# A change to a kernel

A Trainium2 kernel in Tile. Each change is traced through the code before it is run; then its result is given, and at the end why.

## The inputs

From the reference program:

~~~python
D_MODEL = 1024
BATCH = 1
SEQ = 256
DEPTH = 2
N_HEADS = 8
N_KV_HEADS = 2
HEAD_DIM = 64
Q_PER_KV = N_HEADS // N_KV_HEADS
ATTN_WIDTH = N_HEADS * HEAD_DIM
KV_WIDTH = N_KV_HEADS * HEAD_DIM
N_BRANCH = 3
CMP_LEN = 32
CMP_STRIDE = 16
CMP_HIDDEN = 128
SEL_LEN = 64
SEL_TOPK = 16
N_LOCAL_SEL = 2
WINDOW = 512
Q_BLOCK = 64
CONV_WIDTH = D_MODEL // 2
CONV_KERNEL = 31
MIX_WIDTH = ATTN_WIDTH + CONV_WIDTH
IN_WIDTH = ATTN_WIDTH + 6 * KV_WIDTH + N_HEADS * N_BRANCH + 2 * CONV_WIDTH
ROPE_THETA = 500000.0
ROPE_DIM = HEAD_DIM // 4
D_FF = 7 * D_MODEL // 2
N_EXPERTS = 8
TOP_K = 2
MOE_BLOCK = 128
EPS = 1e-6
kernel_name = "hybrid_nsa_conformer_moe"
_drawn_inputs = setup_inputs
def setup_inputs(seed: int = 0) -> dict:
    key = jax.random.key(seed)
    keys = list(jax.random.split(key, 32))
    def nrm(i, shape, scale):
        return scale * jax.random.normal(keys[i], shape, jnp.float32)
    n_dense = (DEPTH + 1) // 2
    n_moe = DEPTH // 2
    x = nrm(0, (BATCH, SEQ, D_MODEL), 1.0)
    offsets = jax.random.randint(keys[1], (BATCH, 1), 0, 2048, dtype=jnp.int32)
    positions = offsets + jnp.arange(SEQ, dtype=jnp.int32)[None, :]
    return {
        "x": x,
        "positions": positions,
        "attn_norm_g": 1.0 + nrm(2, (DEPTH, D_MODEL), 0.02),
        "ffn_norm_g": 1.0 + nrm(3, (DEPTH, D_MODEL), 0.02),
        "w_in": nrm(4, (DEPTH, D_MODEL, IN_WIDTH), D_MODEL ** -0.5),
        "w_out": nrm(5, (DEPTH, MIX_WIDTH, D_MODEL), MIX_WIDTH ** -0.5),
        "q_norm_g": 1.0 + nrm(6, (DEPTH, HEAD_DIM), 0.02),
        "k_norm_g": 1.0 + nrm(7, (DEPTH, N_BRANCH, HEAD_DIM), 0.02),
        "cmp_pos_k": nrm(8, (DEPTH, CMP_LEN, HEAD_DIM), 0.1),
        "cmp_w1_k": nrm(9, (DEPTH, CMP_LEN * HEAD_DIM, CMP_HIDDEN), (CMP_LEN * HEAD_DIM) ** -0.5),
        "cmp_w2_k": nrm(10, (DEPTH, CMP_HIDDEN, HEAD_DIM), CMP_HIDDEN ** -0.5),
        "cmp_pos_v": nrm(11, (DEPTH, CMP_LEN, HEAD_DIM), 0.1),
        "cmp_w1_v": nrm(12, (DEPTH, CMP_LEN * HEAD_DIM, CMP_HIDDEN), (CMP_LEN * HEAD_DIM) ** -0.5),
        "cmp_w2_v": nrm(13, (DEPTH, CMP_HIDDEN, HEAD_DIM), CMP_HIDDEN ** -0.5),
        "conv_w": nrm(14, (DEPTH, CONV_KERNEL, CONV_WIDTH), CONV_KERNEL ** -0.5),
        "conv_b": nrm(15, (DEPTH, CONV_WIDTH), 0.02),
        "conv_ln_g": 1.0 + nrm(16, (DEPTH, CONV_WIDTH), 0.02),
        "conv_ln_b": nrm(17, (DEPTH, CONV_WIDTH), 0.02),
        "ffn_w_gate": nrm(18, (n_dense, D_MODEL, D_FF), D_MODEL ** -0.5),
        "ffn_w_up": nrm(19, (n_dense, D_MODEL, D_FF), D_MODEL ** -0.5),
        "ffn_w_down": nrm(20, (n_dense, D_FF, D_MODEL), D_FF ** -0.5),
        "moe_router": nrm(21, (n_moe, D_MODEL, N_EXPERTS), D_MODEL ** -0.5),
        "moe_w_gate": nrm(22, (n_moe, N_EXPERTS, D_MODEL, D_FF), D_MODEL ** -0.5),
        "moe_w_up": nrm(23, (n_moe, N_EXPERTS, D_MODEL, D_FF), D_MODEL ** -0.5),
        "moe_w_down": nrm(24, (n_moe, N_EXPERTS, D_FF, D_MODEL), D_FF ** -0.5),
    }
def setup_inputs(seed=0):
    import zlib
    import numpy as np
    out = dict(_drawn_inputs(seed))
    spreads = {}
    factors = {'q_norm_g': 5.735, 'k_norm_g': 4.23, 'cmp_pos_k': 7.492, 'conv_ln_b': 3.154}
    for name, (base, spread) in spreads.items():
        noise = np.random.default_rng([zlib.crc32(name.encode()), seed]).standard_normal(out[name].shape)
        drawn = base * np.exp(spread * noise) if base else spread * noise
        out[name] = jnp.asarray(drawn.astype(out[name].dtype))
    for name, factor in factors.items():
        out[name] = (out[name] * factor).astype(out[name].dtype)
    return out
~~~

## The kernel

This version passes the check below. Parts that the changes do not touch are left out, as marked.

~~~python
import math
from contextlib import ExitStack
import numpy as np
import concourse.bass as bass
import concourse.tile as tile
from concourse import mybir
from concourse.bass import ds
from concourse._compat import with_exitstack
F32 = mybir.dt.float32
F32R = mybir.dt.float32r
I32 = mybir.dt.int32
BF16 = mybir.dt.bfloat16
# ... lines 13 to 29 left out
NE = 8
# ... lines 31 to 61 left out
def trunk(ctx: ExitStack, tc: tile.TileContext, x, positions, attn_norm_g, ffn_norm_g, w_in, w_out,
# ... lines 63 to 69 left out
    rawp = ctx.enter_context(tc.tile_pool(name="rawp", bufs=RAW))
    wp = ctx.enter_context(tc.tile_pool(name="wp", bufs=WB))
# ... lines 72 to 76 left out
    pacc = ctx.enter_context(tc.tile_pool(name="pacc", bufs=2, space=PSUM))
# ... lines 78 to 84 left out
        return pacc.tile([P, 2, 512], F32, name=name, tag="acc")
    def w_rows(w, k0, nk, c0, ncol):
        return w[k0 * P:(k0 + nk) * P, c0:c0 + ncol].rearrange("(k p) c -> p k c", p=P)
    def in_items(layer):
        w = w_in[layer]
        its = [(w_rows(w, 0, DK, 512, 256), DK, 256)]
# ... lines 91 to 96 left out
        parts = {"ph0": cmp1, "kv": rows(768), "uA": conv_in(0), "uB": conv_in(1), "kvc": its, "gt": []}
        its = rows(0)
        for name in dict.fromkeys(SEQ.split()):
            its += parts.get(name, [])
        return its + [(w_rows(w_out[layer], kk * 2, 2, 0, D), 2, D) for kk in range(4)]
    def mix_items(wg, wu, wd, fc):
        its = []
# ... lines 104 to 126 left out
    class Stream:
        def __init__(self):
            self.raws, self.parts, self.loaded, self.freed, self.split = {}, [], 0, 0, 0
# ... lines 130 to 133 left out
                r = rawp.tile([P, 2048], F32, name="raw").rearrange("p (a n) -> p a n", a=na)
# ... lines 135 to 147 left out
        def convert(self, upto):
            while self.split < min(upto, 2 * len(self.order[0])):
# ... lines 150 to 156 left out
                h = wp.tile([P, per, nn], F32R, name="wh", tag="wh")
# ... lines 158 to 160 left out
                self.parts += [(self.split, h[:, a], lo[:, a]) for a in range(per)]
# ... lines 162 to 164 left out
        def take(self, ahead=WB):
            if not self.parts:
                self.convert(self.split + 1)
            g, h, lo = self.parts.pop(0)
# ... lines 169 to 385 left out
    for layer in range(DEPTH):
        phase = ExitStack()
        act = phase.enter_context(tc.tile_pool(name="attn", bufs=1))
        sm = phase.enter_context(tc.tile_pool(name="attn_sm", bufs=2))
# ... lines 390 to 410 left out
        def q_head(k):
            ws.append(stream.take(0))
# ... lines 413 to 513 left out
        for pair in range(2):
            nd = NDT[pair]
            ng = nd + NPT[pair]
            vs.append([lambda c=c, j=j: tap_v(c, j) for j in range(nd) for c in (2 * pair, 2 * pair + 1)])
            ps.append([lambda pair=pair, j=j, nd=nd, ng=ng: tap_p(pair, j, j == nd, j == ng - 1)
                       for j in range(nd, ng)])
            gs.append([lambda c=c, j=j, ng=ng: tap_g(c, j, j == ng) for j in range(ng, CONV_K)
# ... lines 521 to 815 left out
        def out_mm(w, kf, b):
            if len(pout) == b:
                pout.append(acc_bank("pout"))
# ... lines 819 to 874 left out
        sm = phase.enter_context(tc.tile_pool(name="mixer_sm", bufs=2))
# ... lines 876 to 894 left out
        if layer % 2 == 0:
# ... lines 896 to 915 left out
            def ffn_in(fc, beside=None):
                banks = []
                for bank in (bank_a, bank_b):
# ... lines 919 to 927 left out
                    banks.append(pbk)
# ... lines 929 to 936 left out
            def ffn_first():
                pg = [bank_a("pgt") for _ in range(NB)]
                ws = []
                def head(k):
                    ws.append(stream.take(0))
# ... lines 942 to 949 left out
                for k in range(DK):
                    w = stream.take()
                    for b in range(NB):
                        token_mm(pu[b], w, b, k)
                        if k < 1:
                            sgs.append(sm.tile([P, 512], F32, name="sgt", tag="sg"))
# ... lines 956 to 1031 left out
        slot = act.tile([P, NB, NE], F32, name="slot")
        nc.vector.scalar_tensor_tensor(slot.rearrange("p b e -> p (b e)"), ppos[:, :2 * NE], 1.0,
                                       sel.rearrange("p b e -> p (b e)"), op0=ALU.add, op1=ALU.mult)
        nc.vector.tensor_scalar(slot, slot, 1.0, None, op0=ALU.subtract)
# ... lines 1036 to 1117 left out
        def moe_in(e, fc, beside):
# ... lines 1119 to 1122 left out
            for bank in (bank_a, bank_b):
                pg = bank("pg")
                for k in range(DK):
# ... lines 1126 to 1133 left out
                    if k % 4 == 1 and spread:
                        spread.pop(0)()
                if (e, fc) == (0, 0) and bank is bank_a:
                    slot_scale()
                pgu.append(pg)
            for j in range(2 if last else 1):
                fs = slice(j * 256, (j + 1) * 256) if last else slice(0, 512)
                nc.vector.scalar_tensor_tensor(sg[:, fs], pgu[1][:, fs], srs[e], sg[:, fs],
                                               op0=ALU.mult, op1=ALU.mult)
            return sg
        def moe_tr(e, fc, sg):
            fh = mx2.tile([P, 4, P], F32R, name="fh")
            fl = mx2.tile([P, 4, P], F32R, name="fl")
            if (e, fc) == (NE - 1, 6):
                for j in range(2):
                    pt = bank_a("pt").rearrange("p (k t) -> p k t", k=4)[:, :2]
                    for k in range(2):
                        nc.tensor.transpose(pt[:, k], sg[:, (2 * j + k) * P:(2 * j + k + 1) * P], ident)
                    evac_split(fh[:, 2 * j:2 * j + 2], fl[:, 2 * j:2 * j + 2], pt)
                    stream.more()
            else:
                transpose_split(sg, fh, fl, bank_a)
            hid[e, fc] = fh, fl
        def moe_out(e, fc, amid=None):
            fh, fl = hid.pop((e, fc))
            if fc == 0:
                pds[e] = [acc_bank("pd")[:, 0] for _ in range(2)] if e == NE - 1 else acc_bank("pd")
            pd = pds[e] if e == NE - 1 else [pds[e][:, n] for n in range(2)]
            def mm(w, k, n):
                ns = slice(n * 512, (n + 1) * 512)
                mm3(pd[n], fh[:, k], fl[:, k], w[0][:, ns], w[1][:, ns], fc == 0 and k == 0, fc == 6 and k == 3)
            if (e, fc) != (NE - 1, 6):
                for k in range(4):
                    w = stream.take()
                    if amid and k == 2:
                        amid()
                    for n in range(2):
                        mm(w, k, n)
                if fc == 6:
                    scaled(e, 0)
                    scaled(e, 1)
            else:
                ws = stream.take_group(4)
                for n in range(2):
                    for k in range(3):
                        mm(ws[k], k, n)
                for n in range(2):
                    mm(ws[3], 3, n)
                    scaled(e, n)
        ohTs, ys, pcs = {}, {}, {}
        def turn_one_hot(e):
            pt = bank_b("poh").rearrange("p (b t) -> p b t", b=4)
            for b in range(NB):
                nc.tensor.transpose(pt[:, b], ohs[e // 2].bitcast(F32)[:, b, e % 2], ident)
            ohTs[e] = sm.tile([P, NB, P], F32R, name="ohT")
            nc.scalar.copy(ohTs[e], pt[:, :NB])
        def scaled(e, n):
            if n == 0:
                ys[e] = [nsm.tile([P, D], F32R, name=name, tag="xn") for name in ("yh", "yl")]
            yh, yl = [y[:, n * 512:(n + 1) * 512] for y in ys[e]]
            pd = pds[e][n] if e == NE - 1 else pds[e][:, n]
            nc.scalar.activation(yh, pd, AF.Copy, scale=sgate[e])
            nc.vector.scalar_tensor_tensor(yl, pd, sgate[e], yh.bitcast(F32),
                                           op0=ALU.mult, op1=ALU.subtract)
        def combine(e, n, b):
            ns = slice(n * 512, (n + 1) * 512)
            yh, yl = [y[:, ns] for y in ys[e]]
            if e == NE - 1:
                pc = bank_b("pcomb")
            else:
                if (n, b) == (0, 0):
                    pcs[e] = acc_bank("pcomb")
                pc = pcs[e][:, b]
            nc.tensor.matmul(pc, ohTs[e][:, b], yh, start=True, stop=False)
            nc.tensor.matmul(pc, ohTs[e][:, b], yl, start=False, stop=True)
            nc.vector.tensor_tensor(xt[:, b, ns], xt[:, b, ns], pc, op=ALU.add)
            if e == NE - 1:
                nc.sync.dma_start(out[0, b * P:(b + 1) * P, ns], xt[:, b, ns])
        prev = None
        beside, spread = [], []
        parts = [(n, b) for n in range(2) for b in range(NB)]
# ... lines 1215 to 1221 stand in the diff
                if fc == 2 and e % 2 == 1 and e + 1 < NE:
                    beside += gather((e + 1) // 2, (bank_b, bank_b))
                if fc == 4 and (e == 0 or e % 2 == 1 and e + 1 < NE):
                    beside += slot_values((e + 1) // 2)
                if fc == 5:
                    beside += [lambda e=e: turn_one_hot(e)]
                if down_first(layer, NE - 1 - e, fc):
                    moe_out(*prev)
                    sg = moe_in(e, fc, beside)
                    moe_tr(e, fc, sg)
                else:
                    sg = moe_in(e, fc, beside)
                    if prev is not None:
                        moe_out(*prev, lambda: moe_tr(e, fc, sg))
                    else:
                        beside += [lambda: None, lambda e=e, fc=fc, sg=sg: moe_tr(e, fc, sg)]
                run_side(2)
                prev = e, fc
        moe_out(*prev)
        for n, b in parts:
            combine(NE - 1, n, b)
        manual.close()
        n_over = nc.values_load(ostat_i[0:1, 3:4], min_val=0, max_val=3)
        def raw_tile(src, shape):
            r = rawp.tile([P, 2048], F32, name="raw").rearrange("p (a n) -> p a n", a=shape[0])
            nc.sync.dma_start(r, src)
            return r
        with tc.For_i(0, n_over) as j:
            e = nc.values_load(ostat_i[0:1, ds(j, 1)], engines=[mybir.EngineType.SP], min_val=0, max_val=NE - 1)
            io = sm.tile([P, P], F32, name="io", tag="gt", bufs=1)
            nc.vector.tensor_scalar(io, iot, float(P), None, op0=ALU.add)
            og = sm.tile([P, NB, 2], F32, name="og")
            nc.vector.tensor_copy(og[:, :, 0], ogate[:, :, ds(j, 1)].rearrange("p b o -> p (b o)"))
            nc.vector.tensor_copy(og[:, :, 1], rs)
            o2h = sm.tile([P, NB, 2, P], F32R, name="o2h", tag="oh")[:, :, 0]
            for b in range(NB):
                nc.vector.tensor_scalar(o2h[:, b], io, oslot[:, b, ds(j, 1)], None, op0=ALU.is_equal)
            o2f = o2h.bitcast(F32)
            pog = bank_b("pog")
            pot = bank_a("pot").rearrange("p (b t) -> p b t", b=4)
            for b in range(NB):
                nc.tensor.matmul(pog[:, :2], o2f[:, b], og[:, b], start=(b == 0), stop=(b == NB - 1))
                nc.tensor.transpose(pot[:, b], o2f[:, b], ident)
            og2 = sm.tile([P, 2], F32, name="og2")
            nc.vector.tensor_copy(og2, pog[:, :2])
            oT = sm.tile([P, NB, P], F32, name="oT", tag="ohT")
            nc.vector.tensor_copy(oT, pot[:, :NB])
            xo = act2.tile([P, DK, P], F32, name="xo", tag="actH")
            for k in range(0, DK, 4):
                px = bank_b("px").rearrange("p (k s) -> p k s", k=4)
                for kk in range(4):
                    for m, src in enumerate((hH, hL)):
                        for b in range(NB):
                            nc.tensor.matmul(px[:, kk], src[:, b, (k + kk) * P:(k + kk + 1) * P], o2h[:, b],
                                             start=(m == 0 and b == 0), stop=(m == 1 and b == NB - 1))
                nc.vector.tensor_tensor(xo[:, k:k + 4], px, gT[:, k:k + 4, None].to_broadcast([P, 4, P]), op=ALU.mult)
            pd = acc_bank("pd")
            for fc in range(7):
                pgu = []
                for w in (moe_w_gate, moe_w_up):
                    pg = (bank_a if w is moe_w_gate else bank_b)("pg")
                    for kk in range(2):
                        wr = raw_tile(w[i][ds(e, 1), kk * 512:(kk + 1) * 512, fc * 512:(fc + 1) * 512]
                                         .rearrange("o (k p) c -> p (o k) c", p=P), (4, 512))
                        for k in range(4):
                            kf = kk * 4 + k
                            nc.tensor.matmul(pg, xo[:, kf], wr[:, k], start=(kf == 0), stop=(kf == DK - 1))
                    pgu.append(pg)
                sg = sm.tile([P, 512], F32, name="sgm", bufs=2)
                nc.scalar.activation(sg, pgu[0], AF.Silu, scale=og2[:, 1:2])
                nc.vector.scalar_tensor_tensor(sg, pgu[1], og2[:, 1:2], sg, op0=ALU.mult, op1=ALU.mult)
                pt = bank_a("pt").rearrange("p (k t) -> p k t", k=4)
                for k in range(4):
                    nc.tensor.transpose(pt[:, k], sg[:, k * P:(k + 1) * P], ident)
                fo = mx2.tile([P, 4, P], F32, name="fo", tag="fh")
                nc.vector.tensor_copy(fo, pt)
                for kk in range(2):
                    wr = raw_tile(moe_w_down[i][ds(e, 1), fc * 512 + kk * 256:fc * 512 + kk * 256 + 256]
                                     .rearrange("o (k p) c -> p (o k) c", p=P), (2, D))
                    for k in range(2):
# ... lines 1302 to 1318 left out
def kernel(**inputs):
# ... lines 1320 to 1326 left out
    for name in _INS:
        a = _np.ascontiguousarray(inputs[name])
        arrays[f"in_{name}_dram"] = a
        args.append(nc.dram_tensor(f"in_{name}_dram", a.shape, _mybir.dt.from_np(a.dtype), kind="ExternalInput").ap())
    for i, (shape, dtype) in enumerate(_OUTS):
        dt = _mybir.dt.from_np(_np.dtype(dtype))
        args.append(nc.dram_tensor(f"out_{i}_dram", shape, dt, kind="ExternalOutput").ap())
# ... lines 1334 to 1337 left out
~~~

## The check

Each version is built for the chip and then run in the instruction-level simulator with its race detector on. The run must end, and the outputs must be finite and agree with the reference within bounds. A version can fail by a data race, a semaphore race, a deadlock, NaN or inf, wrong values, a read of memory that it has not written, or a refusal by the build. The simulator fills memory that was never written with NaN and refuses most reads of bytes that still belong to an earlier tile. Tile gives a tile its slot at its first write; tiles of one tag take their slots in the order in which the code first writes them, while other ready work may be reordered; a deadlock over slots is found when the kernel is built.

## Change 1, to the kernel above

~~~diff
--- before.py
+++ after.py
@@ -1215,7 +1215,10 @@
         for e in range(NE):
             for fc in range(7):
                 if fc == 1 and e:
-                    spread += [lambda e=e, n=n, b=b: combine(e - 1, n, b) for n, b in parts]
+                    for n, b in parts:
+                        if e < NE - 1:
+                            spread.append(lambda: None)
+                        spread.append(lambda e=e, n=n, b=b: combine(e - 1, n, b))
                 if fc == 1 and e % 2 == 1 and e + 1 < NE:
                     one_hot(e + 1)
                     one_hot(e + 2)
~~~

### Trace

1. The diff has one hunk, in the expert loop at `fc == 1 and e`. The single `spread += [...]` of four `combine(e - 1, n, b)` lambdas becomes a loop over `parts`. It places a `lambda: None` before each combine when `e < NE - 1`. No tile, tag, shape or index is added. What moves is when the `combine` matmuls, the `xt` adds and the `pcs` allocation (tag `acc`, pool `pacc`, bufs=2) are issued.

2. Bindings. `parts` is `[(0,0),(0,1),(1,0),(1,1)]` if NB is 2 (SEQ 256 over 128 partitions). The new lambda binds `e=e, n=n, b=b` as defaults, so there is no late capture. The loop names `n, b` are rebound later by `for n, b in parts`, which is harmless. The dummy takes no arguments, as `spread.pop(0)()` requires.

3. Are all entries consumed? `moe_in` walks `for bank in (bank_a, bank_b)` and `for k in range(DK)`, with DK = 1024/128 = 8. The pop fires at k = 1 and k = 5 in each bank, so four times per call. For e = 1: eight entries enter at fc = 1. Call (1,1) pops None, (0,0), None, (0,1); call (1,2) pops None, (1,0), None, (1,1). The list is empty before (1,3). For e = 4 and e = 6 the same holds. For e = 7 only four entries enter, all popped in (7,1). Every combine runs exactly once, in order.

4. Is the `pcs` handle valid? `if (n, b) == (0, 0): pcs[e] = acc_bank("pcomb")` still runs first. The later three read `pcs[0]` under the same key. Its shape `[P, 2, 512]` gives each `b` one 2 KiB bank. Combine (1,0) reuses bank b=0 after (0,0) has been read by the `xt` add; it opens with `start=True`, which clears and overwrites. That write after a read is tracked by Tile, as with the former spacing.

5. Can the two `acc` slots deadlock? Without `down_first`, the order around e = 1 is: pd0 last read by `scaled(0, 0)` and `scaled(0, 1)`, called at the end of `moe_out(0, 6)` in iteration (1,0). Then pcomb0 is first written in `moe_in(1,1)`. Then `moe_out(1,0)` makes pd1. Pd0 holds slot 0, pcomb0 slot 1, pd1 slot 0 again. Pcomb0 now lives until the last add in (1,2). Pd1 needs only pd0's slot, whose reads do not depend on the delayed combines. In (1,2) no printed line asks for a third: `moe_out(1,1)` reuses `pds[1]`, and gather is handed `bank_b`. Pcomb1 comes in (2,1), well after (1,2).

6. The same with `down_first` true at (1,1): pd1 is written first, into slot 1, and pcomb0 then takes pd0's slot. Both live through (1,2); again two tiles, no third. The body of `down_first` is left out, but both orders close here.

7. What of the last expert, whose `moe_out(7,0)` asks for two `acc_bank("pd")` tiles? Both slots must be free. It runs in iteration (7,1); pcomb6 must be entirely read by then. Since `e < NE - 1` is false for e = 7, no dummies enter, and all four pops finish inside `moe_in(7,1)`, ahead of `moe_out(7,0)` on the ordinary branch. Were dummies present, pcomb6 would still be waiting for (7,2) while pd7 needed its slot; the condition excludes this.

8. Do the longer-lived sources survive? `ys[0]` (tag `xn`) is written in (1,0), now read until (1,2); the next `scaled` pair comes in (2,0). `ohTs[0]` was turned in the (0,5) work; the next `ohT` is queued at (1,5). `sgate` is read by `scaled`, not by combine. In between, `one_hot` runs at fc = 1 and gather starts at fc = 2 for odd e. Their bodies are left out; the printed call passes gather only `bank_b`.

9. `xt` is read and written by the adds. For expert 7 the output DMAs come after its own combines, long after expert 6's adds. The sums keep their expert order per `(n, b)`, so rounding is unchanged.

10. Nothing found fails. The riskiest access is pcomb's longer hold on an `acc` slot into fc = 2; steps 5 to 7 close it by two live tiles at most and by the `e < NE - 1` exemption. A remaining doubt is an unseen `acc` or `xn` user in gather or one_hot. The forecast is a pass.

Verdict before the run: it passes the check (chance of passing: 90 in 100).

### Result

The version passed the check. It also gave the right result on a Trainium2 chip.

## Why change 1 passed

A near version deadlocked:

~~~text
DeadlockException: Deadlock detected!
Tile pd_13599 (needed by I-13607, InstMatmult from kernel.py::226) is waiting for a slot of tag 'acc' of pool 'pacc' (bufs=2); all of that tag's slots are held by pcomb_13532, pd_13598.
Tile wh_13612 (needed by I-13614, InstTensorCopy from kernel.py::159) is waiting for a slot of tag 'wh' (without tag= or offset=, a tile's tag is its name) of pool 'wp' (bufs=4); all of that tag's slots are held by wh_13562, wh_13572, wh_13587, wh_13600.
[cut]
~~~

From that version to this one:

~~~diff
--- before.py
+++ after.py
@@ -1216,5 +1216,8 @@
             for fc in range(7):
                 if fc == 1 and e:
-                    spread += [f for n, b in parts for f in (lambda: None, lambda e=e, n=n, b=b: combine(e - 1, n, b))]
+                    for n, b in parts:
+                        if e < NE - 1:
+                            spread.append(lambda: None)
+                        spread.append(lambda e=e, n=n, b=b: combine(e - 1, n, b))
                 if fc == 1 and e % 2 == 1 and e + 1 < NE:
                     one_hot(e + 1)
~~~

The delicate place is the changeover to the last expert in pool `pacc`, tag `acc`, which has bufs=2. Every earlier expert takes one accumulator, `acc_bank("pd")`; expert 7 takes two, through `[acc_bank("pd")[:, 0] for _ in range(2)]`. Before `moe_out(7, 0)`, `pcomb` for expert 6 must therefore have been read for the last time.

`moe_in` pops `spread` at k = 1 and 5 of two banks, four times a call. Because of `if e < NE - 1`, expert 7 queues four entries. All four combines are issued in `moe_in(7, 1)`, and both slots can become free. Experts 1 to 6 queue eight entries at fc 1, popped over fc 1 and 2, where one `pd` beside `pcomb` fills two slots and no printed line asks for a third.

The near version padded expert 7 too. Two combines were then left for `moe_in(7, 2)`, behind `moe_out(7, 0)`. Its message matches: `pcomb_13532` and `pd_13598` hold both slots, and `pd_13599` waits. That these are expert 6's `pcomb` and expert 7's pair is likely, since the message prints no expert. The full `wh` tag is likely the back-up behind that stall. The rule of two slots comes from the code's `bufs=2` and the message; that matmuls start and complete in program order comes from the Trainium skill's TensorE page.

The trace in hindsight. The forecast was right. Step 7 decided it: two `pd` tiles for expert 7, four undelayed pops in `moe_in(7, 1)`, and the exemption that prevents `pcomb` from lasting into fc 2. It also predicted the deadlock that the near version's message shows. Step 3's counts hold: 2 banks times 2 pops give 4 a call, so 8 entries take two calls and 4 take one. Step 6 covered both orders because the body of `down_first` is left out; step 7 took the ordinary branch, which the near message supports, as `pcomb_13532` already held a slot when `pd_13599` waited. Step 8 rested partly on the unprinted bodies of `gather` and `one_hot`. The pass settles the doubt about an unseen `acc` or `xn` user for this version.

To carry over. When a change spreads the readers of a PSUM tile over more loop trips, check the trip in which another tile of the same tag is first written, and separately any last trip that takes more slots than the others.
